# A change to a kernel

A Trainium2 kernel in Tile. Each change is traced through the code before it is run; then its result is given, and at the end why.

## The inputs

From the reference program:

~~~python
D_MODEL = 2048
BATCH = 1
SEQ = 256
DEPTH = 1
GRID_W = 64
N_MEM = 256
NA_HEADS = 8
NA_HEAD_DIM = 128
NA_MAX_ROWS = 8
NA_COLS = 16
RET_HEADS = 8
RET_QK_DIM = 128
RET_V_DIM = 256
RET_CHUNK = 128
ROPE_BASE = 10000.0
XA_HEADS = 4
XA_HEAD_DIM = 256
D_FF = 4 * D_MODEL
N_BRANCH = 3
EPS = 1e-6
NA_W = NA_HEADS * NA_HEAD_DIM
RET_QK_W = RET_HEADS * RET_QK_DIM
RET_V_W = RET_HEADS * RET_V_DIM
XA_W = XA_HEADS * XA_HEAD_DIM
IN_SPLITS = (NA_W, NA_W, NA_W, RET_QK_W, RET_QK_W, RET_V_W, RET_V_W, XA_W, D_MODEL, D_MODEL, D_MODEL)
D_IN = sum(IN_SPLITS)
kernel_name = 'hybrid_na_retention_memxattn_encoder'
_drawn_inputs = setup_inputs
def setup_inputs(seed: int = 0) -> dict:
    key = jax.random.key(seed)
    ks = jax.random.split(key, 24)
    f32 = jnp.float32
    def nrm(k, shape, scale):
        return jax.random.normal(k, shape, f32) * scale
    def gain(k, shape):
        return 1.0 + 0.02 * jax.random.normal(k, shape, f32)
    e = 5.0 + np.arange(RET_HEADS, dtype=np.float32)
    base_logit = jnp.asarray(np.log(np.power(2.0, e) - 1.0).astype(np.float32))
    return {
        'x': nrm(ks[0], (BATCH, SEQ, D_MODEL), 1.0),
        'mem': nrm(ks[1], (BATCH, N_MEM, D_MODEL), 1.0),
        'norm_mix_g': gain(ks[2], (DEPTH, D_MODEL)),
        'w_in': nrm(ks[3], (DEPTH, D_MODEL, D_IN), D_MODEL ** -0.5),
        'na_q_norm_g': gain(ks[4], (DEPTH, NA_HEAD_DIM)),
        'na_k_norm_g': gain(ks[5], (DEPTH, NA_HEAD_DIM)),
        'na_rpb': nrm(ks[6], (DEPTH, NA_HEADS, 2 * NA_MAX_ROWS - 1, 2 * NA_COLS - 1), 0.02),
        'ret_decay_logit_fwd': base_logit[None] + nrm(ks[7], (DEPTH, RET_HEADS), 0.01),
        'ret_decay_logit_bwd': base_logit[None] + nrm(ks[8], (DEPTH, RET_HEADS), 0.01),
        'ret_gn_g': gain(ks[9], (DEPTH, RET_V_W)),
        'mem_norm_g': gain(ks[10], (DEPTH, D_MODEL)),
        'w_mem_kv': nrm(ks[11], (DEPTH, D_MODEL, 2 * XA_W), D_MODEL ** -0.5),
        'xa_q_norm_g': gain(ks[12], (DEPTH, XA_HEAD_DIM)),
        'xa_k_norm_g': gain(ks[13], (DEPTH, XA_HEAD_DIM)),
        'w_br_na': nrm(ks[14], (DEPTH, NA_W, D_MODEL), NA_W ** -0.5),
        'w_br_ret': nrm(ks[15], (DEPTH, RET_V_W, D_MODEL), RET_V_W ** -0.5),
        'w_br_mem': nrm(ks[16], (DEPTH, XA_W, D_MODEL), XA_W ** -0.5),
        'w_out': nrm(ks[17], (DEPTH, D_MODEL, D_MODEL), D_MODEL ** -0.5),
        'norm_ffn_g': gain(ks[18], (DEPTH, D_MODEL)),
        'w_ff1': nrm(ks[19], (DEPTH, D_MODEL, D_FF), D_MODEL ** -0.5),
        'w_ff2': nrm(ks[20], (DEPTH, D_FF, D_MODEL), D_FF ** -0.5),
    }
def setup_inputs(seed=0):
    import zlib
    import numpy as np
    out = dict(_drawn_inputs(seed))
    spreads = {}
    factors = {'norm_mix_g': 3.82,
     'na_q_norm_g': 113.234,
     'na_k_norm_g': 35.403,
     'na_rpb': 200.0,
     'ret_gn_g': 22.584,
     'mem_norm_g': 21.984,
     'xa_q_norm_g': 21.981,
     'xa_k_norm_g': 8.0,
     'norm_ffn_g': 12.071}
    for name, (base, spread) in spreads.items():
        noise = np.random.default_rng([zlib.crc32(name.encode()), seed]).standard_normal(out[name].shape)
        drawn = base * np.exp(spread * noise) if base else spread * noise
        out[name] = __import__('jax').numpy.asarray(drawn.astype(out[name].dtype))
    for name, factor in factors.items():
        out[name] = (out[name] * factor).astype(out[name].dtype)
    return out
~~~

## The kernel

This version passes the check below. Parts that the changes do not touch are left out, as marked.

~~~python
import math
from contextlib import ExitStack
import numpy as np
from numpy.lib.stride_tricks import sliding_window_view
import concourse.bass as bass
import concourse.tile as tile
from concourse import mybir
from concourse.masks import make_identity
from concourse._compat import with_exitstack
F32 = mybir.dt.float32
F32R = mybir.dt.float32r
AF = mybir.ActivationFunctionType
ALU = mybir.AluOpType
AX = mybir.AxisListType
P = 128
D = 2048
S = 256
NT = S // P
KT = D // P
CW = 512
UK = 2
DFF = 4 * D
GRID_W = 64
NA_H, NA_D = 8, 128
RET_H, RET_QK, RET_V = 8, 128, 256
XA_H, XA_D = 4, 256
EPS = 1e-6
GAINS = [("g_mix", KT), ("g_ffn", KT), ("g_mem", KT), ("g_gn", KT), ("ret_logits", 2 * RET_H),
         ("gq", 1), ("gk", 1), ("gxq", 2), ("gxk", 2)]
TABLES = [("mask", S), ("cos", NT * 64), ("sin", NT * 64), ("dist_f", 3 * P), ("dist_b", 3 * P)]
class Task:
    def __init__(self, gen, after=()):
        self.gen = gen
        self.after = list(after)
        self.done = False
        self.want, self.not_before = None, 0
    def ready(self, now):
        return now >= self.not_before and all(a.done for a in self.after)
    def step(self, now):
        try:
            want = next(self.gen)
        except StopIteration:
            self.done = True
            return
        self.want, delay = want if want is not None else (None, 1)
        self.not_before = now + delay
@with_exitstack
def encoder_layer(ctx: ExitStack, tc: tile.TileContext, a, out):
    nc = tc.nc
    const = ctx.enter_context(tc.tile_pool(name="const", bufs=1))
    wp = ctx.enter_context(tc.tile_pool(name="wp", bufs=4))
    qp = ctx.enter_context(tc.tile_pool(name="qp", bufs=30))
    wk = ctx.enter_context(tc.tile_pool(name="wk", bufs=12))
    st = ctx.enter_context(tc.tile_pool(name="st", bufs=4))
    ps_m = ctx.enter_context(tc.tile_pool(name="ps_m", bufs=2, space=bass.MemoryType.PSUM))
    ps_t = ctx.enter_context(tc.tile_pool(name="ps_t", bufs=2, space=bass.MemoryType.PSUM))
    ps_s = ctx.enter_context(tc.tile_pool(name="ps_s", bufs=2, space=bass.MemoryType.PSUM))
    f = lambda t: t.bitcast(F32)
    def load_pack(name, parts, after=None):
        t = const.tile([P, sum(w for _, w in parts)], F32, name=f"c_{name}")
        if after is not None:
# ... lines 62 to 68 left out
    cst = load_pack("gains", GAINS)
    warm = const.tile([P, 1], F32, name="warm")
    nc.vector.memset(warm, 0.0)
    nc.scalar.activation(warm, warm, AF.Copy)
    def split(hi, lo, src, scale=None):
        if scale is None:
            nc.scalar.activation(hi, src, AF.Copy)
            nc.vector.tensor_tensor(lo, src, f(hi), op=ALU.subtract)
        else:
            nc.scalar.activation(hi, src, AF.Copy, scale=scale)
            nc.vector.scalar_tensor_tensor(lo, src, scale, f(hi), op0=ALU.mult, op1=ALU.subtract)
    def mm3(o, lh, ll, rh, rl, start, stop):
        nc.tensor.matmul(o, lhsT=lh, rhs=rh, start=start, stop=False)
        nc.tensor.matmul(o, lhsT=lh, rhs=rl, start=False, stop=False)
        nc.tensor.matmul(o, lhsT=ll, rhs=rh, start=False, stop=stop)
    def t2(name, dt=F32):
        return wk.tile([P, NT, S], dt, name=name, tag="t2")
    def t2f(name):
        return t2(name).rearrange("p t s -> p (t s)")
    def quad(name, dt=F32R):
        return qp.tile([P, 4, S], dt, name=name, tag="quad")
    def quad_f(name):
        return quad(name, F32).rearrange("p a s -> p (a s)").rearrange("p (t c) -> p t c", t=NT)
    class Lhs:
        def __init__(self, name):
            self.name, self.q = name, {}
        def quads(self, i):
            if i not in self.q:
                self.q[i] = [quad(f"{self.name}{i}_{x}") for x in ("hi", "lo")]
            return self.q[i]
# ... lines 99 to 111 stand in the diff
        u = st.tile([P, 8], F32, name="rs_u")
        y0 = st.tile([P, 8], F32, name="rs_y0")
        t = st.tile([P, 8], F32, name="rs_t")
        y = st.tile([P, 8], F32, name="rs_y") if dst is None else dst
        nc.gpsimd.tensor_scalar(u[:, :n], ss, 1.0 / count, EPS, op0=ALU.mult, op1=ALU.add)
        nc.gpsimd.tensor_tensor(y0[:, :n], u[:, :n], neg_half[:, :n], op=ALU.pow)
        nc.vector.tensor_tensor(t[:, :n], y0[:, :n], y0[:, :n], op=ALU.mult)
        nc.vector.tensor_tensor(t[:, :n], t[:, :n], u[:, :n], op=ALU.mult)
        nc.vector.tensor_scalar(t[:, :n], t[:, :n], -0.5, 1.5, op0=ALU.mult, op1=ALU.add)
        nc.vector.tensor_tensor(y[:, :n], y0[:, :n], t[:, :n], op=ALU.mult)
        return y
    hT = Lhs("hT")
    r_x = const.tile([P, 8], F32, name="r_x")
    r_m = const.tile([P, 8], F32, name="r_m")
    def load_T(src, k0, n=UK):
        xt = t2("xt_in")
        for j in range(0, UK, n):
            nc.sync.dma_start(xt[:, j:j + n, :], src[:, k0 + j:k0 + j + n, :])
        return xt
    def split_T(dst, xt, g, k0):
        for j in range(UK):
            split(*dst.at(k0 + j), xt[:, j, :], g[:, k0 + j:k0 + j + 1])
    def stats_task(src, dst):
        nh = D // CW
        ss = const.tile([P, NT, nh], F32, name=f"ss_{src.tensor.name}")
        for h in range(nh):
            for t in range(NT):
                xx = wk.tile([P, CW], F32, name="x_in", bufs=1)
                nc.sync.dma_start(xx, src[t * P:(t + 1) * P, h * CW:(h + 1) * CW])
                yield
                nc.scalar.activation(xx, xx, AF.Square, accum_out=ss[:, t, h:h + 1])
        s2 = st.tile([P, NT], F32, name="s2")
        nc.vector.tensor_reduce(s2, ss, axis=AX.X, op=ALU.add)
        rsqrt_mean(s2, NT, D, dst)
    tasks = []
    def spawn(gen, after=()):
        t = Task(gen, after)
        tasks.append(t)
        return t
    def run_tasks(now, n=2):
        given = set()
        for t in list(tasks):
            if n == 0:
                break
            if t.ready(now) and t.want not in given:
                if t.want is not None:
                    given.add(t.want)
                t.step(now)
                n -= 1
# ... lines 161 to 179 stand in the diff
        for j, s in enumerate(parts(i)):
            nc.sync.dma_start(raw[:, s], w[u][:, s])
# ... lines 182 to 189 stand in the diff
        raw = raws.pop(i)
        hi = wp.tile([P, UK, CW], F32R, name="w_hi")
        lo = wp.tile([P, UK, CW], F32R, name="w_lo")
        for s in parts(i):
# ... lines 194 to 222 stand in the diff
    def transposes(src, blocks):
        pt = ps_t.tile([P, 4, P], F32, name="pt")
        for j, b in enumerate(blocks):
            nc.tensor.transpose(pt[:, j, :], src[:, b * P:(b + 1) * P], ident)
        return pt
    def new_T(name):
        return [quad(f"{name}_{x}") for x in ("hi", "lo")]
    def normed_T(acc, r, width, gains, dstT):
        nh = CW // width
        raw = []
        for t in range(NT):
            q = t2f("qraw")
            nc.scalar.activation(q, acc[t], AF.Copy)
            raw.append(q)
        def go():
            yield None, 1 if len(units_done) > KT else 5
            ssq = st.tile([P, NT, 4], F32, name="ssq")
            for t in range(NT):
                sq = t2f("junk")
                nc.scalar.activation(sq, raw[t], AF.Square, scale=r[:, t:t + 1])
                nc.vector.tensor_reduce(ssq[:, t, :nh], sq.rearrange("p (h d) -> p h d", h=nh), axis=AX.X, op=ALU.add)
                yield
            ssv = ssq[:, :, :nh] if nh == 4 else ssq[:, :, 0:nh]
            if nh == 4:
                y = rsqrt_mean(ssq.rearrange("p t h -> p (t h)"), NT * nh, width)
                ys = [y[:, t * nh:(t + 1) * nh] for t in range(NT)]
            else:
                ys = []
                for t in range(NT):
                    ys.append(rsqrt_mean(ssv[:, t, :], nh, width))
            for t in range(NT):
                nc.vector.tensor_scalar_mul(ys[t][:, :nh], ys[t][:, :nh], r[:, t:t + 1])
                rv = raw[t].rearrange("p (h d) -> p h d", h=nh)
                nc.vector.tensor_tensor(
                    rv, rv, ys[t][:, :nh].unsqueeze(2).broadcast_to([P, nh, width]), op=ALU.mult)
            yield "pt", 4
            for t in range(NT):
                pt = transposes(raw[t], range(4))
                for js, g in gains:
                    split(dstT[0][:, js, t * P:(t + 1) * P], dstT[1][:, js, t * P:(t + 1) * P],
                          pt[:, js, :], g)
                if t == 0:
                    yield "pt", 1
        return go()
    def new_v():
        return [quad(f"v_{x}").rearrange("p a s -> p (a s)").rearrange("p (t c) -> p t c", t=NT)
                for x in ("hi", "lo")]
    def evac_v(acc, r, v):
        for t in range(NT):
            split(v[0][:, t, :], v[1][:, t, :], acc[t], r[:, t:t + 1])
    def transposed_split(e):
        pt = ps_t.tile([P, 2, S], F32, name="pt")
        for qt in range(NT):
            for kt in range(NT):
                nc.tensor.transpose(pt[:, kt, qt * P:(qt + 1) * P], e[:, qt, kt * P:(kt + 1) * P], ident)
        pT = [t2(f"pT_{x}", F32R) for x in ("hi", "lo")]
        split(pT[0], pT[1], pt)
        return pT
    def softmax_rows(e, src, m):
        nm = st.tile([P, 1], F32, name="nm")
        nc.vector.tensor_scalar_mul(nm, m, -1.0)
        sm = st.tile([P, 1], F32, name="sm", bufs=8)
        nc.scalar.activation(e, src, AF.Exp, bias=nm, accum_out=sm)
        ri = st.tile([P, 1], F32, name="ri")
        nc.vector.reciprocal(ri, sm)
        nc.vector.tensor_scalar_mul(e, e, ri)
    na_env = {}
    def na_head(h, qkT, j, v, hv, oT):
        bias = t2("na_bias")
        nc.gpsimd.dma_start(bias, a["rpb"][h])
        yield None, 2
        nc.vector.tensor_tensor(bias, bias, cst["mask"].unsqueeze(1).broadcast_to([P, NT, S]), op=ALU.add)
        yield "ps", 2
        s = ps_s.tile([P, NT, S], F32, name="ps")
        for qt in range(NT):
            q = slice(qt * P, (qt + 1) * P)
            mm3(s[:, qt, :], qkT[0][:, j, q], qkT[1][:, j, q], qkT[0][:, 2 + j, :], qkT[1][:, 2 + j, :], True, True)
# ... lines 300 to 309 left out
        o = ps_s.tile([P, NT, S], F32, name="ps")
        for kt in range(NT):
# ... lines 312 to 316 left out
        s = ps_s.tile([P, NT, S], F32, name="ps")
# ... lines 318 to 330 left out
        o = ps_s.tile([P, NT, S], F32, name="ps")
# ... lines 332 to 337 left out
    def decay_task():
# ... lines 339 to 342 left out
        V = nc.vector
        V.scalar_tensor_tensor(ax, x, -1.0, x, op0=ALU.mult, op1=ALU.max)
        nc.scalar.activation(z, ax, AF.Exp, scale=-1.0)
        V.tensor_scalar(p_, z, 2.0, None, op0=ALU.add)
        V.reciprocal(p_, p_)
        V.tensor_tensor(s_, z, p_, op=ALU.mult)
        V.tensor_tensor(q, s_, s_, op=ALU.mult)
# ... lines 350 to 353 left out
        V.scalar_tensor_tensor(p_, p_, 1.0, s_, op0=ALU.add, op1=ALU.mult)
        V.tensor_scalar(lg, x, 0.0, None, op0=ALU.min)
# ... lines 356 to 367 left out
    def ret_qk(acc, dstT):
        rot = []
        for t in range(NT):
# ... lines 371 to 373 left out
            cos, sin = cst["cos"][:, t], cst["sin"][:, t]
# ... lines 375 to 377 left out
            nc.vector.scalar_tensor_tensor(
                q.rearrange("p (n d) -> p n d", d=64), acc[t].rearrange("p (n d) -> p n d", d=64),
                rt, cos.unsqueeze(1).broadcast_to([P, 8, 64]), op0=ALU.mult, op1=ALU.mult)
            nc.vector.scalar_tensor_tensor(bv[:, :, 0, :], av[:, :, 1, :], rt, sb4, op0=ALU.mult, op1=ALU.mult)
            nc.vector.scalar_tensor_tensor(bv[:, :, 1, :], av[:, :, 0, :], rt, sb4, op0=ALU.mult, op1=ALU.mult)
            qv = q.rearrange("p (n x d) -> p n x d", x=2, d=64)
            nc.vector.tensor_tensor(qv[:, :, 0, :], qv[:, :, 0, :], bv[:, :, 0, :], op=ALU.subtract)
            nc.vector.tensor_tensor(qv[:, :, 1, :], qv[:, :, 1, :], bv[:, :, 1, :], op=ALU.add)
            rot.append(q)
        def go():
            for t in range(NT):
                yield "pt", 2 - t
                pt = transposes(rot[t], range(4))
                split(dstT[0][:, :, t * P:(t + 1) * P], dstT[1][:, :, t * P:(t + 1) * P], pt)
        return go()
    def ret_head(h, j, qkT, v, gs, oT):
        Fd = na_env["Fd"]
        yield "ps", 2
        s = ps_s.tile([P, NT, S], F32, name="ps")
        for kt in range(NT):
            k = slice(kt * P, (kt + 1) * P)
            mm3(s[:, kt, :], qkT[0][:, 2 + j, k], qkT[1][:, 2 + j, k], qkT[0][:, j, :], qkT[1][:, j, :], True, True)
        pr = t2("pr")
        for kt in range(NT):
            nc.vector.tensor_tensor(pr[:, kt, :], s[:, kt, :], Fd[h][:, P * (1 - kt):P * (1 - kt) + S], op=ALU.mult)
        prT = [t2(f"prT_{x}", F32R) for x in ("hi", "lo")]
        split(prT[0], prT[1], pr)
        yield "ps", 2
        o = ps_s.tile([P, NT, S], F32, name="ps")
        c = slice(j * RET_V, (j + 1) * RET_V)
        for qt in range(NT):
            q = slice(qt * P, (qt + 1) * P)
            for kt in range(NT):
                mm3(o[:, qt, :], prT[0][:, kt, q], prT[1][:, kt, q], v[0][:, kt, c], v[1][:, kt, c],
                    kt == 0, kt == NT - 1)
# ... lines 413 to 417 left out
        rstd = rsqrt_mean(mv[:, :, 1], NT, 1)
        z = t2("z")
        for qt in range(NT):
            nc.vector.tensor_scalar(z[:, qt, :], o[:, qt, :], mv[:, qt, 0:1], rstd[:, qt:qt + 1],
                                    op0=ALU.subtract, op1=ALU.mult)
        nc.vector.tensor_tensor(z, z, gs[:, :, c], op=ALU.mult)
        yield "pt", 3
        pt = ps_t.tile([P, 2, S], F32, name="pt")
        for qt in range(NT):
            for et in range(2):
                nc.tensor.transpose(pt[:, et, qt * P:(qt + 1) * P], z[:, qt, et * P:(et + 1) * P], ident)
        for et in range(2):
            g = cst["g_gn"][:, 2 * h + et:2 * h + et + 1]
            split(*oT.at(2 * h + et), pt[:, et, :], g)
    def w_chunk(name, c):
        return a[name][c]
    def consts_task():
        make_identity(nc, ident)
        nc.vector.tensor_scalar_mul(cst["gq"], cst["gq"], NA_D ** -0.5)
        nc.vector.tensor_scalar_mul(cst["gxq"], cst["gxq"], XA_D ** -0.5)
        yield None, 14
        cst.update(load_pack("tables", TABLES, r_x[:, 0:1]))
        for n in ("cos", "sin"):
            cst[n] = cst[n].rearrange("p (t d) -> p t d", t=NT)
    spawn(consts_task())
    spawn(stats_task(a["x"], r_x))
    memT = Lhs("memT")
    def mem_task():
        xt = []
        for k in range(0, KT + 2 * UK, UK):
            if k < KT:
                xt.append(load_T(a["memT"], k))
# ... lines 450 to 457 stand in the diff
        wi[0] += 1
        return w_chunk("w_in", c)
    for g in range(2):
        st_g = {"tasks": [], "T": []}
        def done_qk(acc, st_g=st_g):
            T = new_T("na_qkT")
            st_g["T"].append(T)
            st_g["tasks"].append(spawn(normed_T(acc, r_x, NA_D, [
                (slice(0, 2), cst["gq"][:, 0:1]), (slice(2, 4), cst["gk"][:, 0:1])], T)))
        def done_v(acc, st_g=st_g, g=g):
            v = new_v()
            evac_v(acc, r_x, v)
            for hh in range(4):
                spawn(na_head(4 * g + hh, st_g["T"][hh // 2], hh % 2, v, hh, env["oT_na"]),
                      [st_g["tasks"][hh // 2]])
        chunk(win(), hT, KT, done_qk)
        chunk(win(), hT, KT, done_qk)
        chunk(win(), hT, KT, done_v)
    for g in range(2):
        st_g = {}
        def done_k(acc, st_g=st_g):
            st_g["k"] = new_T("xa_kT")
            st_g["tk"] = spawn(normed_T(acc, r_m, XA_D, [
                (slice(dt, 4, 2), cst["gxk"][:, dt:dt + 1]) for dt in range(2)], st_g["k"]))
        def done_v(acc, st_g=st_g):
            st_g["v"] = new_v()
            evac_v(acc, r_m, st_g["v"])
        def done_q(acc, st_g=st_g, g=g):
            st_g["q"] = new_T("xa_qT")
            tq = spawn(normed_T(acc, r_x, XA_D, [
                (slice(dt, 4, 2), cst["gxq"][:, dt:dt + 1]) for dt in range(2)], st_g["q"]))
            for j in range(2):
                spawn(xa_head(2 * g + j, st_g["q"], st_g["k"], st_g["v"], j, env["oT_mem"]), [tq, st_g["tk"]])
        chunk(w_chunk("w_mem_kv", 2 * g), memT, KT, done_k)
        chunk(w_chunk("w_mem_kv", 2 * g + 1), memT, KT, done_v)
        chunk(win(), hT, KT, done_q)
    def branch(wname, oT_key, nkt, first, last):
        for c in range(4):
            gate = {}
            def done_gate(acc, gate=gate):
                sg = quad_f("sg")
                for t in range(NT):
                    nc.scalar.activation(sg[:, t, :], acc[t], AF.Sigmoid, scale=r_x[:, t:t + 1])
                gate["sg"] = sg
            def done_br(acc, gate=gate, c=c):
                if first:
                    env["merged", c] = quad_f("merged")
                m = env["merged", c]
                for t in range(NT):
                    if first:
                        nc.vector.tensor_tensor(m[:, t, :], acc[t], gate["sg"][:, t, :], op=ALU.mult)
                    else:
                        tmp = t2f("junk")
                        nc.vector.tensor_tensor(tmp, acc[t], gate["sg"][:, t, :], op=ALU.mult)
                        nc.vector.tensor_tensor(m[:, t, :], m[:, t, :], tmp, op=ALU.add)
                if last:
                    def go():
                        for t in range(NT):
                            yield "pt", 2 - t
                            pt = transposes(m[:, t, :], range(4))
                            split(*env["mT"].at(4 * c, 4, slice(t * P, (t + 1) * P)), pt)
                    spawn(go())
            chunk(win(), hT, KT, done_gate)
            chunk(w_chunk(wname, c), env[oT_key], nkt, done_br)
    branch("w_br_na", "oT_na", 8, True, False)
    branch("w_br_mem", "oT_mem", 8, False, False)
    for g in range(4):
        st_g = {}
        def done_qk(acc, st_g=st_g):
            st_g["T"] = new_T("ret_qkT")
            st_g["t"] = spawn(ret_qk(acc, st_g["T"]))
        def done_v(acc, st_g=st_g):
            st_g["v"] = new_v()
            evac_v(acc, r_x, st_g["v"])
        def done_g(acc, st_g=st_g, g=g):
            gs = quad_f("gs")
            for t in range(NT):
                nc.scalar.activation(gs[:, t, :], acc[t], AF.Sigmoid, scale=r_x[:, t:t + 1])
                nc.vector.scalar_tensor_tensor(gs[:, t, :], acc[t], r_x[:, t:t + 1], gs[:, t, :],
                                               op0=ALU.mult, op1=ALU.mult)
            for j in range(2):
                spawn(ret_head(2 * g + j, j, st_g["T"], st_g["v"], gs, env["oT_ret"]), [st_g["t"]])
        chunk(win(), hT, KT, done_qk)
        chunk(win(), hT, KT, done_v)
# ... lines 542 to 548 stand in the diff
            for t in range(NT):
                nc.vector.tensor_tensor(x1[:, t, :], acc[t], x1[:, t, :], op=ALU.add)
            def go():
                for t in range(NT):
                    junk = t2f("junk")
                    nc.scalar.activation(junk, x1[:, t, :], AF.Square, accum_out=ss2[:, t, c:c + 1])
# ... lines 555 to 562 stand in the diff
                    for t in range(NT):
                        for j in range(2):
                            k = 4 * c + 2 * jj + j
# ... lines 566 to 604 stand in the diff
            do_split(i)
# ... lines 606 to 611 stand in the diff
            spawn(mem_task())
        if i == 100:
            spawn(decay_task())
        if i == u_out - 4:
            for c in range(4):
                env["x1", c] = quad_f("x1")
                nc.gpsimd.dma_start(env["x1", c],
                                    a["x"][:, c * CW:(c + 1) * CW].rearrange("(t p) d -> p t d", p=P))
        do_mm(i)
        units_done.append(i)
        run_tasks(i)
    i = n_units
    while tasks:
        run_tasks(i)
        i += 1
def _cols():
    na_w, rq_w, rv_w, xa_w = NA_H * NA_D, RET_H * RET_QK, RET_H * RET_V, XA_H * XA_D
    o = np.cumsum([0, na_w, na_w, na_w, rq_w, rq_w, rv_w, rv_w, xa_w, D, D, D])
    na_q, na_k, na_v, rq, rk, rv, rg, xq, g_na, g_ret, g_mem = o[:11]
    out = []
    def add(s, n):
        out.append(np.arange(s, s + n))
    for g in range(2):
        for p in range(2):
            h = 4 * g + 2 * p
            add(na_q + h * NA_D, 2 * NA_D)
            add(na_k + h * NA_D, 2 * NA_D)
        add(na_v + 4 * g * NA_D, 4 * NA_D)
    add(xq, xa_w)
    add(g_na, D)
    add(g_mem, D)
    for g in range(4):
        add(rq + 2 * g * RET_QK, 2 * RET_QK)
        add(rk + 2 * g * RET_QK, 2 * RET_QK)
        add(rv + 2 * g * RET_V, 2 * RET_V)
        add(rg + 2 * g * RET_V, 2 * RET_V)
    add(g_ret, D)
    return np.concatenate(out)
def _mem_cols():
    xa_w = XA_H * XA_D
    out = []
    for g in range(2):
        for s in (0, xa_w):
            out.append(np.arange(s + g * CW, s + (g + 1) * CW))
    return np.concatenate(out)
def _tiles(w, split_rows=1, uk=UK, cw=CW):
    k, n = w.shape
    kk = k // split_rows
    w = w.reshape(split_rows, kk // (uk * P), uk, P, n // cw, cw)
    w = w.transpose(0, 4, 1, 3, 2, 5)
    return np.ascontiguousarray(w).reshape(split_rows * (n // cw), kk // (uk * P), P, uk * cw)
def kernel(**inputs):
# ... lines 664 to 668 left out
    half = RET_QK // 2
    inv = np.power(f32(10000.0), -np.arange(half, dtype=f32) / f32(half))
    ang = np.arange(S, dtype=f32)[:, None] * inv[None, :]
    tok = lambda t: np.ascontiguousarray(t.reshape(NT, P, -1).transpose(1, 0, 2))
    colT = lambda t: np.ascontiguousarray(t.reshape(-1, P).T)
    xT = lambda t: np.ascontiguousarray(t.T.reshape(KT, P, S).transpose(1, 0, 2))
    c = np.arange(GRID_W)
    cs = np.clip(c - 8, 0, GRID_W - 16)
    ok = (c[None, :] >= cs[:, None]) & (c[None, :] < cs[:, None] + 16)
    mask = np.where(ok, f32(0), f32(-1e30))
    dist = np.arange(3 * P, dtype=f32)[None, :] - P - np.arange(P, dtype=f32)[:, None]
    rpb = sliding_window_view(
        np.pad(v["na_rpb"][0][:, 4:11], ((0, 0), (0, 0), (GRID_W - 16, GRID_W - 16))),
        GRID_W, axis=-1)[:, :, ::-1, :]
    bias = np.stack([rpb[:, 3 - r:7 - r].transpose(0, 2, 1, 3) for r in range(S // GRID_W)], axis=1)
    bias = bias.reshape(NA_H, NT, P, S).transpose(0, 2, 1, 3)
    arrays = {
        "x": v["x"][0], "mem": v["mem"][0],
        "xT": xT(v["x"][0]), "memT": xT(v["mem"][0]),
        "w_in": _tiles(v["w_in"][0][:, _cols()]),
# ... lines 689 to 695 stand in the diff
        "gxq": colT(v["xa_q_norm_g"][0]), "gxk": colT(v["xa_k_norm_g"][0]),
        "rpb": bias,
        "ret_logits": np.broadcast_to(
            np.concatenate([v["ret_decay_logit_fwd"][0], v["ret_decay_logit_bwd"][0]]), (P, 2 * RET_H)),
        "cos": tok(np.cos(ang).astype(f32)), "sin": tok(np.sin(ang).astype(f32)),
        "mask": np.tile(mask, (2, 4)),
        "dist_f": np.maximum(dist, f32(0)), "dist_b": np.maximum(-dist, f32(0)),
    }
    for name, parts in (("gains", GAINS), ("tables", TABLES)):
        arrays[name] = np.concatenate([arrays.pop(n).reshape(P, w) for n, w in parts], axis=1)
    arrays = {k: np.ascontiguousarray(x) for k, x in arrays.items()}
    nc = _bacc.Bacc("TRN2", target_bir_lowering=False, num_devices=1)
    aps = {k: nc.dram_tensor(f"in_{k}", x.shape, F32, kind="ExternalInput").ap() for k, x in arrays.items()}
    out = nc.dram_tensor("out_dram", (S, D), F32, kind="ExternalOutput").ap()
    with _tile.TileContext(nc) as tc:
        encoder_layer(tc, aps, out)
    r = _run(nc, [{f"in_{k}": x for k, x in arrays.items()}], core_ids=[0])
    return r.results[0]["out_dram"].reshape(1, S, D)
~~~

## The check

Each version is built for the chip and then run in the instruction-level simulator with its race detector on. The run must end, and the outputs must be finite and agree with the reference within bounds. A version can fail by a data race, a semaphore race, a deadlock, NaN or inf, wrong values, a read of memory that it has not written, or a refusal by the build. The simulator fills memory that was never written with NaN and refuses most reads of bytes that still belong to an earlier tile. Tile gives a tile its slot at its first write; tiles of one tag take their slots in the order in which the code first writes them, while other ready work may be reordered; a deadlock over slots is found when the kernel is built.

## Change 1, to the kernel above

~~~diff
--- before.py
+++ after.py
@@ -99,13 +99,6 @@
         def at(self, k, n=None, tok=slice(None)):
             ks = k % 4 if n is None else slice(k % 4, k % 4 + n)
             return [t[:, ks, tok] for t in self.quads(k // 4)]
-    class Rhs:
-        def __init__(self, name):
-            self.name, self.q = name, {}
-        def at(self, k):
-            if k // 2 not in self.q:
-                self.q[k // 2] = quad(f"{self.name}{k // 2}")
-            return self.q[k // 2][:, k % 2 * 2:k % 2 * 2 + 2, :]
     neg_half = const.tile([P, 8], F32, name="neg_half")
     nc.vector.memset(neg_half, -0.5)
     def rsqrt_mean(ss, n, count, dst=None):
@@ -161,19 +154,21 @@
                 if t.done:
                     tasks.remove(t)
     units = []
-    def chunk(w, x, nkt, done):
-        uk = UK if isinstance(x, Lhs) else 2 * UK
-        nu = nkt // uk
+    def chunk(w, x, nkt, done, to=None):
+        nu = nkt // UK
         state = {}
         for u in range(nu):
-            units.append((w, u, x, u * uk, u == 0, u == nu - 1, done, state))
+            (units if to is None else to).append((w, u, x, u * UK, u == 0, u == nu - 1, done, state))
+    class Product:
+        def __init__(self, mm, acts):
+            self.mm, self.acts = mm, acts
     units_done = []
     raws, splits, x_in = {}, {}, []
     def parts(i):
         n = 2 if i == 0 else 1
         return [slice(j * UK * CW // n, (j + 1) * UK * CW // n) for j in range(n)]
     def issue(i):
-        if i >= len(units):
+        if i >= len(units) or isinstance(units[i], Product):
             return
         w, u = units[i][0], units[i][1]
         raw = wp.tile([P, UK * CW], F32, name="raw", bufs=5)
@@ -182,8 +177,13 @@
             if j == 0 and i < KT // UK:
                 x_in.append(load_T(a["xT"], i * UK, 1 if i == 0 else UK))
         raws[i] = raw
+    def split_w(raw):
+        hi = wp.tile([P, UK, CW], F32R, name="w_hi")
+        lo = wp.tile([P, UK, CW], F32R, name="w_lo")
+        split(hi.rearrange("p k c -> p (k c)"), lo.rearrange("p k c -> p (k c)"), raw)
+        return hi, lo
     def do_split(i):
-        if i >= len(units):
+        if i >= len(units) or isinstance(units[i], Product):
             return
         if i < KT // UK:
             split_T(hT, x_in.pop(0), cst["g_mix"], i * UK)
@@ -194,29 +194,18 @@
             split(hi.rearrange("p k c -> p (k c)")[:, s], lo.rearrange("p k c -> p (k c)")[:, s], raw[:, s])
         splits[i] = (hi, lo)
     def do_mm(i):
+        if isinstance(units[i], Product):
+            units[i].mm()
+            return
         _, _, x, k0, first, last, done, state = units[i]
         if first:
             state["acc"] = [ps_m.tile([P, CW], F32, name=f"acc{t}") for t in range(NT)]
         hi, lo = splits.pop(i)
-        if isinstance(x, Lhs):
-            kts = [(k, t) for k in range(UK) for t in range(NT)]
-            for k, t in (sorted(kts, key=lambda kt: kt[1]) if last else kts):
-                mm3(state["acc"][t], *x.at(k0 + k, tok=slice(t * P, (t + 1) * P)),
-                    hi[:, k, :], lo[:, k, :],
-                    first and k == 0, last and k == UK - 1)
-        else:
-            for b in range(2):
-                acc = state["acc"][b].rearrange("p (x s) -> p x s", x=2)
-                for k in range(2 * UK):
-                    c = (k % 2) * S + b * P
-                    wh, wl = (t[:, k // 2, c:c + P] for t in (hi, lo))
-                    xs = x.at(k0 + k)
-                    end = last and k == 2 * UK - 1
-                    if end:
-                        nc.tensor.matmul(acc[:, 0, :], lhsT=wl, rhs=xs[:, 0, :], start=False, stop=False)
-                    nc.tensor.matmul(acc, lhsT=wh, rhs=xs, start=first and k == 0, stop=end)
-                    if not end:
-                        nc.tensor.matmul(acc[:, 0, :], lhsT=wl, rhs=xs[:, 0, :], start=False, stop=False)
+        kts = [(k, t) for k in range(UK) for t in range(NT)]
+        for k, t in (sorted(kts, key=lambda kt: kt[1]) if first or last else kts):
+            mm3(state["acc"][t], *x.at(k0 + k, tok=slice(t * P, (t + 1) * P)),
+                hi[:, k, :], lo[:, k, :],
+                first and k == 0, last and k == UK - 1)
         if last:
             done(state["acc"])
     ident = const.tile([P, P], F32, name="ident")
@@ -450,8 +439,8 @@
             if k >= 2 * UK:
                 split_T(memT, xt.pop(0), cst["g_mem"], k - 2 * UK)
             yield
-    env = {n: Lhs(n) for n in ("oT_na", "oT_mem", "oT_ret", "mT", "fT0", "fT1", "fT2", "fT3")}
-    env["h2T"] = Rhs("h2T")
+    NPAIR = DFF // (2 * CW)
+    env = {n: Lhs(n) for n in ["oT_na", "oT_mem", "oT_ret", "mT", "h2T"] + [f"fT{p}" for p in range(NPAIR)]}
     wi = [0]
     def win():
         c = wi[0]
@@ -542,7 +531,45 @@
         chunk(win(), hT, KT, done_g)
     branch("w_br_ret", "oT_ret", 16, False, True)
     ss2 = const.tile([P, NT, 4], F32, name="ss2")
-    r2 = const.tile([P, NT], F32, name="r2")
+    r2 = const.tile([P, 8], F32, name="r2")
+    forms = {}
+    def forms_task():
+        for n in ("A11", "A12", "A22", "S1", "S2", "S3", "S4"):
+            forms[n] = [quad(f"h2_{n}_{x}").rearrange("p a s -> p (a s)").rearrange("p (k s) -> p k s", s=P)
+                        for x in ("hi", "lo")]
+        def put(n, k, src):
+            split(*[t[:, k:k + 2, :] for t in forms[n]], src)
+        for b in range(4):
+            y = []
+            for half in range(2):
+                k = 8 * half + 2 * b
+                xn = t2("xn")
+                for t in range(NT):
+                    nc.scalar.activation(xn[:, t, :], env["x1", k // 4][:, t, (k % 4) * P:(k % 4 + 2) * P], AF.Copy,
+                                         scale=r2[:, t:t + 1])
+                yield "pt", 2
+                pt = ps_t.tile([P, 2, S], F32, name="pt")
+                for t in range(NT):
+                    for j in range(2):
+                        nc.tensor.transpose(pt[:, j, t * P:(t + 1) * P], xn[:, t, j * P:(j + 1) * P], ident)
+                yy = t2("h2y")
+                for j in range(2):
+                    nc.scalar.activation(yy[:, j, :], pt[:, j, :], AF.Copy, scale=cst["g_ffn"][:, k + j:k + j + 1])
+                y.append(yy)
+            a11, a21 = (y[0][:, :, t * P:(t + 1) * P] for t in range(NT))
+            a12, a22 = (y[1][:, :, t * P:(t + 1) * P] for t in range(NT))
+            for n, x in (("A11", a11), ("A12", a12), ("A22", a22)):
+                put(n, 2 * b, x)
+            yield
+            s12, s34 = (t2(n).rearrange("p a s -> p (a s)").rearrange("p (f k s) -> p f k s", f=2, k=2)
+                        for n in ("s12", "s34"))
+            V = nc.vector
+            for o, x0, x1, op in ((s12[:, 0], a22, a21, ALU.subtract), (s12[:, 1], a11, s12[:, 0], ALU.subtract),
+                                  (s34[:, 0], a11, a21, ALU.add), (s34[:, 1], a12, s12[:, 1], ALU.subtract)):
+                V.tensor_tensor(o, x0, x1, op=op)
+            for n, x in (("S1", s12[:, 0]), ("S2", s12[:, 1]), ("S3", s34[:, 0]), ("S4", s34[:, 1])):
+                put(n, 2 * b, x)
+            yield
     for c in range(4):
         def done_o(acc, c=c):
             x1 = env["x1", c]
@@ -555,8 +582,7 @@
                 if c == 3:
                     s = st.tile([P, NT], F32, name="s2")
                     nc.vector.tensor_reduce(s, ss2, axis=AX.X, op=ALU.add)
-                    nc.vector.tensor_scalar(s, s, 1.0 / D, EPS, op0=ALU.mult, op1=ALU.add)
-                    nc.vector.reciprocal(r2, s)
+                    rsqrt_mean(s, NT, D, r2)
                 for jj in range(2):
                     yield "pt", 2 - jj
                     pt = ps_t.tile([P, 2, S], F32, name="pt")
@@ -566,39 +592,163 @@
                             nc.tensor.transpose(pt[:, j, t * P:(t + 1) * P], x1[:, t, (k % 4) * P:(k % 4 + 1) * P], ident)
                     for j in range(2):
                         k = 4 * c + 2 * jj + j
-                        hl = env["h2T"].at(k)
-                        split(hl[:, 0, :], hl[:, 1, :], pt[:, j, :], cst["g_ffn"][:, k:k + 1])
+                        split(*env["h2T"].at(k), pt[:, j, :], cst["g_ffn"][:, k:k + 1])
+                if c == 3:
+                    yield None, 4
+                    spawn(forms_task())
             spawn(go())
         chunk(w_chunk("w_out", c), env["mT"], KT, done_o)
-    NQ = 4
-    for qd in range(NQ):
-        for c in range(8):
-            def done_f1(acc, c=c, qd=qd):
-                y = t2("ff1")
-                for b in range(2):
-                    ab = acc[b].rearrange("p (x s) -> p x s", x=2)
-                    nc.scalar.activation(y[:, b, :], ab[:, 1, :], AF.Copy)
-                    nc.vector.tensor_tensor(y[:, b, :], ab[:, 0, :], y[:, b, :], op=ALU.add)
-                nc.vector.scalar_tensor_tensor(y, y, 0.0, y, op0=ALU.max, op1=ALU.mult)
-                split(*env[f"fT{qd}"].at(2 * c, 2), y)
-            chunk(w_chunk("w_ff1", qd * 8 + c), env["h2T"], KT, done_f1)
+    def put_f(p, c, t, y, pt):
+        for j in range(4):
+            nc.tensor.transpose(pt[:, j, :], y[:, j * P:(j + 1) * P], ident)
+        split(*env[f"fT{p}"].at(4 * c, 4, slice(t * P, (t + 1) * P)), pt)
+    for c in range(2):
+        def done_f1(acc, c=c):
+            ys = []
+            for t in range(NT):
+                y = t2f("ff1")
+                nc.scalar.activation(y, acc[t], AF.Relu, scale=r2[:, t:t + 1])
+                ys.append(y)
+            def go():
+                for t in range(NT):
+                    nc.scalar.activation(ys[t], ys[t], AF.Square)
+                for t in range(NT):
+                    yield "pt", 1
+                    put_f(0, c, t, ys[t], ps_t.tile([P, 4, P], F32, name="pt"))
+            spawn(go())
+        chunk(w_chunk("w_ff1", c), env["h2T"], KT, done_f1)
+    ff2 = []
+    for p in range(NPAIR):
         for c in range(4):
-            def done_f2(acc, c=c, qd=qd):
+            def done_f2(acc, c=c, p=p):
                 x1 = env["x1", c]
                 for t in range(NT):
-                    last = qd == NQ - 1
+                    last = p == NPAIR - 1
                     n = 2 if last and c == 3 and t == NT - 1 else 1
                     for b in range(n):
                         bs = slice(b * CW // n, (b + 1) * CW // n)
-                        nc.vector.scalar_tensor_tensor(x1[:, t, bs], acc[t][:, bs], r2[:, t:t + 1], x1[:, t, bs],
-                                                       op0=ALU.mult, op1=ALU.add)
+                        nc.vector.tensor_tensor(x1[:, t, bs], acc[t][:, bs], x1[:, t, bs], op=ALU.add)
                         if last:
                             nc.sync.dma_start(out[t * P:(t + 1) * P, c * CW + bs.start:c * CW + bs.stop],
                                               x1[:, t, bs])
-            chunk(w_chunk("w_ff2", qd * 4 + c), env[f"fT{qd}"], KT, done_f2)
+            chunk(w_chunk("w_ff2", p * 4 + c), env[f"fT{p}"], 8, done_f2, ff2)
+    ring, bank = {}, {}
+    def open_rings():
+        for n in ("b1", "b2"):
+            ring[n] = [quad(f"{n}_{i}", F32).rearrange("p a s -> p (a s)") for i in range(2)]
+    def open_banks():
+        for n, pool, kw in (("X", ps_s, dict(name="ps")), ("M3", ps_s, dict(name="ps")), ("M5", ps_t, dict(name="pt")),
+                            ("M7", ps_t, dict(name="pt")), ("M6", ps_m, dict(name="acc0")),
+                            ("M4", ps_m, dict(name="acc1"))):
+            bank[n] = pool.tile([P, CW], F32, **kw)
+    def product(b, form, k, hl, start, stop):
+        hi, lo = hl
+        ah, al = forms[form]
+        for j in range(UK):
+            mm3(bank[b], ah[:, UK * k + j, :], al[:, UK * k + j, :], hi[:, j, :], lo[:, j, :],
+                start and j == 0, stop and j == UK - 1)
+    L_SPLIT, L_LOAD = 3, 5
+    def seven(p, out_units):
+        w1, w2 = w_chunk("w_ff1", 2 * p), w_chunk("w_ff1", 2 * p + 1)
+        V = nc.vector
+        e = {}
+        NK = 4
+        def raw_load(key, src):
+            e[key] = wp.tile([P, UK * CW], F32, name="raw", bufs=5)
+            nc.sync.dma_start(e[key], src)
+        def ring_load(n, k, src):
+            if not ring:
+                open_rings()
+            nc.sync.dma_start(ring[n][k % 2], src)
+        def ring_add(n, k, src):
+            nc.gpsimd.dma_start(ring[n][k % 2], src, accum_op=ALU.add)
+        def do(key, raw, add=None):
+            if add is not None:
+                V.tensor_tensor(raw, raw, add, op=ALU.add)
+            e[key] = split_w(raw)
+        def m1(k):
+            def mm():
+                if not bank:
+                    open_banks()
+                product("X", "A11", k, e.pop(("s1", k)), k == 0, k == NK - 1)
+                if k == NK - 1:
+                    e["u2"] = t2f("u2")
+                    nc.scalar.activation(e["u2"], bank["X"], AF.Copy)
+            return Product(mm, [(L_LOAD, lambda: raw_load(("r1", k), w1[k])),
+                                (L_SPLIT, lambda: do(("s1", k), e.pop(("r1", k))))])
+        def m2(k):
+            def mm():
+                product("X", "A12", k, e.pop(("s2", k)), False, k == NK - 1)
+                if k == NK - 1:
+                    y = e["c11"] = t2f("c11")
+                    nc.scalar.activation(y, bank["X"], AF.Relu)
+                    nc.scalar.activation(y, y, AF.Square)
+            return Product(mm, [(L_LOAD, lambda: raw_load(("r21", k), w1[NK + k])),
+                                (L_SPLIT, lambda: do(("s2", k), e[("r21", k)]))])
+        def m3(k):
+            def mm():
+                product("M3", "S4", k, e.pop(("s3", k)), k == 0, k == NK - 1)
+            return Product(mm, [(8, lambda: ring_load("b2", k, w2[NK + k])),
+                                (L_SPLIT, lambda: do(("s3", k), ring["b2"][k % 2]))])
+        def m5(k):
+            def mm():
+                product("M5", "S1", k, e.pop(("s5", k)), k == 0, k == NK - 1)
+            return Product(mm, [(12, lambda: ring_load("b1", k, w1[k])),
+                                (9, lambda: ring_add("b1", k, w2[k])),
+                                (L_SPLIT, lambda: do(("s5", k), ring["b1"][k % 2]))])
+        def m6(k):
+            def pre():
+                do(("s6", k), ring["b1"][k % 2], ring["b2"][k % 2])
+                ring_add("b2", k, w2[k])
+            def mm():
+                product("M6", "S2", k, e.pop(("s6", k)), k == 0, k == NK - 1)
+                if k == NK - 1:
+                    V.tensor_tensor(e["u2"], bank["M6"], e["u2"], op=ALU.subtract)
+                    e["c12"] = t2f("c12")
+                    V.tensor_tensor(e["c12"], bank["M5"], e["u2"], op=ALU.add)
+                    V.tensor_tensor(e["c12"], bank["M3"], e["c12"], op=ALU.add)
+            return Product(mm, [(L_SPLIT, pre)])
+        def m4(k):
+            def mm():
+                product("M4", "A22", k, e.pop(("s4", k)), k == 0, k == NK - 1)
+            return Product(mm, [(L_SPLIT, lambda: do(("s4", k), ring["b1"][k % 2], e.pop(("r21", k))))])
+        def m7(k):
+            def mm():
+                product("M7", "S3", k, e.pop(("s7", k)), k == 0, k == NK - 1)
+                if k == NK - 1:
+                    u3 = e["u2"]
+                    V.tensor_tensor(u3, u3, bank["M7"], op=ALU.subtract)
+                    e["c22"] = t2f("c22")
+                    V.tensor_tensor(e["c22"], bank["M5"], u3, op=ALU.add)
+                    V.tensor_tensor(u3, bank["M4"], u3, op=ALU.add)
+                    e["c21"] = u3
+                    spawn(out_task())
+            return Product(mm, [(L_SPLIT, lambda: do(("s7", k), ring["b2"][k % 2]))])
+        def out_task():
+            for n, scale in (("c12", 1.0), ("c21", 1.0), ("c22", -1.0)):
+                nc.scalar.activation(e[n], e[n], AF.Relu, scale=scale)
+                nc.scalar.activation(e[n], e[n], AF.Square)
+            for n, c, t, b in (("c11", 0, 0, "M6"), ("c12", 1, 0, "M3"), ("c21", 0, 1, "M7"), ("c22", 1, 1, "M5")):
+                yield None, 1
+                put_f(p, c, t, e[n], bank[b].rearrange("p (j s) -> p j s", j=4))
+        out_units += [m1(k) for k in range(NK)]
+        for k in range(NK):
+            out_units += [m3(k), m5(k)] + ([m7(k - 1)] if k else []) + [m6(k), m2(k), m4(k)]
+        out_units.append(m7(NK - 1))
+    LAG = 5
+    for p in range(1, NPAIR):
+        sv = []
+        seven(p, sv)
+        n = 16 - (LAG if p == 1 else 0)
+        for i, x in enumerate(sv):
+            units.append(x)
+            for _ in range((i + 1) * n // len(sv) - i * n // len(sv)):
+                units.append(ff2.pop(0))
+    units.extend(ff2)
     LOADS, SPLITS = 4, 2
     n_units = len(units)
-    u_out = n_units - 256 - 32
+    u_out = next(i for i, u in enumerate(units) if u[2] is env["mT"])
+    LEAD = 12
     for i in range(LOADS):
         issue(i)
         if i < SPLITS:
@@ -606,6 +756,11 @@
     for i in range(n_units):
         issue(i + LOADS)
         do_split(i + SPLITS)
+        for j in range(i, min(i + LEAD + 1, n_units)):
+            if isinstance(units[j], Product):
+                for lead, fn in units[j].acts:
+                    if lead == j - i:
+                        fn()
         if i == 20:
             spawn(stats_task(a["mem"], r_m))
         if i == 28:
@@ -689,7 +844,7 @@
         "w_mem_kv": _tiles(v["w_mem_kv"][0][:, _mem_cols()]),
         "w_br_na": _tiles(v["w_br_na"][0]), "w_br_mem": _tiles(v["w_br_mem"][0]),
         "w_br_ret": _tiles(v["w_br_ret"][0]), "w_out": _tiles(v["w_out"][0]),
-        "w_ff1": _tiles(v["w_ff1"][0], 1, 2 * UK, CW // 2), "w_ff2": _tiles(v["w_ff2"][0], 4),
+        "w_ff1": _tiles(v["w_ff1"][0]), "w_ff2": _tiles(v["w_ff2"][0], 8),
         "g_mix": colT(v["norm_mix_g"][0]), "g_mem": colT(v["mem_norm_g"][0]), "g_ffn": colT(v["norm_ffn_g"][0]),
         "g_gn": colT(v["ret_gn_g"][0]),
         "gq": colT(v["na_q_norm_g"][0]), "gk": colT(v["na_k_norm_g"][0]),
~~~

### Trace

1. The hunks, in order.
- `Rhs` is removed; `h2T` becomes an `Lhs` (tag `quad`, 8 slots as hi/lo pairs).
- `chunk` always uses `UK` and takes a list `to`. `Product` units are skipped by `issue` and `do_split`. `split_w` uses tags `w_hi`/`w_lo`.
- `do_mm` keeps only the `Lhs` path and sorts by t on first or last.
- `r2` grows to [P, 8]. `forms_task` writes 14 quads, using `t2` and `pt` tiles.
- `done_o` uses `rsqrt_mean` and spawns `forms_task` when c == 3.
- FF1 is two plain chunks, then `seven(p)` for p = 1..7. It uses six held PSUM banks, four ring quads, `raw` tiles and accumulating DMAs.
- FF2 units are interleaved, `u_out` is found by search, and `LEAD` = 12 drives the acts.
- The host tiling of `w_ff1` and `w_ff2` changes.

2. Removal of `Rhs`. Its only user was `env["h2T"]`, which is now an `Lhs`. `split(*env["h2T"].at(k), ...)` receives the two [P, S] views it needs, so this closes.

3. Host layouts. `_tiles(w_ff1)` gives 16 chunks of 8 units, each 1024 wide. `_tiles(w_ff2, 8)` gives 32 chunks of 4 units. `w_chunk("w_ff2", p * 4 + c)` peaks at 31 and `2 * p + 1` at 15. The unit counts agree: w_out 4 × 8 = 32, FF1 plain 2 × 8 = 16.

4. Timeline. Let O be `u_out`. w_out takes units O..O+31. FF1 chunk 0 takes O+32..O+39 and chunk 1 takes O+40..O+47. The first seven starts at O+48. `search u[2] is env["mT"]` stops before any `Product`, so subscripting is legal.

5. Is h2T ready for FF1? `done_o(3)` runs at O+31, and its `go` steps the same trip: stats, `r2`, then `yield "pt", 2`. At O+33 it writes k = 12, 13 and at O+34 k = 14, 15. FF1 reads k0 = 12 at O+38 and k0 = 14 at O+39. `r2` is written at O+31 and first read at O+39. Both close.

6. When does `forms_task` start? After O+34, `yield None, 4` holds until O+38, and there `spawn(forms_task())` runs. `run_tasks` iterates over `list(tasks)`, a copy, so the first step is at O+39.

7. Steps of `forms_task`. For b = 0:
- O+39: `xn`, then `yield "pt", 2`.
- O+41: transposes of half 0, `xn` of half 1, `yield "pt", 2`.
- O+43: transposes of half 1, then `put` of A11, A12, A22, then `yield`.
- O+44: S1..S4, then `yield`.
- O+45: b = 1 begins.

The period is 6 units, so the A forms of b are put at O+43+6b: 43, 49, 55, 61. The S forms come at 44, 50, 56, 62. Competition for "pt" cannot make this earlier. The form task is also ahead of the FF1 tasks in the list, so it loses nothing at O+41 or O+49.

8. Positions of the products for p = 1. n = 16 − 5 = 11 and `len(sv)` = 4 + 20 + 4 = 28. Entry i sits at O+48 + i + floor(11i/28). m1(0), m1(1), m1(2) are at O+48, O+49, O+50. An FF2 unit is at O+51, m1(3) at O+52, m3(0) at O+53, m5(0) at O+54, m6(0) at O+56, m2(0) at O+57, m3(1) at O+60, m7(0) at O+63.

9. Is A11 written when m1 reads it? `product("X", "A11", k, ...)` reads `ah[:, UK * k + j, :]`, columns 2k and 2k+1. These are written only by `split(*[t[:, k:k + 2, :] for t in forms[n]], src)` with k = 2b, so b = k.
- m1(0), O+48: written at O+43, good.
- m1(1), O+49: the put of b = 1 is in `run_tasks(O+49)`, and the loop body calls `do_mm(i)` before `run_tasks(i)`. The read is traced first.
- m1(2), O+50: the put is at O+55.
- m1(3), O+52: the put is at O+61.

Tile orders a traced read before a later traced write, so the matmul of m1(1) will not wait for the split. No other line writes these columns. The bytes in them are either never written or left by an earlier quad. This fault holds on every schedule.

10. Do other forms come late? m3(1) at O+60 reads S4 of b = 1, written at O+50. m2(0) reads A12 of b = 0 from O+43. m5(1) at O+61 reads S1 from O+50. These close; only the m1 run outpaces its producer.

11. Could the build stop first over quad slots? Near O+45 the live quads are at most x1 4, h2T 8, fT0 2, forms 14, b1 and b2 one each: 30 of 30. The next first write is fT0's second pair at O+48, and h2T's last read is at O+47, so 8 are free. Later x1 4, forms 14, rings 4 and two fT pairs of 4 give 30. fT0 ends within seven(2) before fT2 is first written. No cycle.

12. PSUM slots. X and M3 keep both `ps`, M5 and M7 both `pt`, M6 and M4 one slot each of `acc0` and `acc1`. M7 is first written at O+63, after the last `pt` of `forms_task` at O+61. M5 holds one from O+54, and the other `pt` slot serves the forms at 55, 59 and 61. FF2 chunks rotate through the one remaining slot of each acc tag. No deadlock.

13. `raw` and split slots. Around O+43 three raws are live of 5. `r21` lives from five units before m2 to m4's split, with few FF2 raws beside it. Split results exist for units i..i+3 at most, 4 of 4. Both close.

14. New operands. `ring_add` issues the accumulating DMA from gpsimd, the issuer that the Trainium skill's DMA page requires for accumulate. Its destination names each element once, and Tile waits on the earlier load. VectorE sums take at most one PSUM input each, e.g. `bank["M6"]` with `e["u2"]`. Legal.

15. x1 reuse. The first `done_f2` adds into x1[0] near O+62. `forms_task` reads x1[0] only for b = 0 and 1, done by O+47, so that update does not disturb it.

16. Weighing. Slots and operand rules appear to let the build through. The first fault met is m1(1) at O+49 reading columns 2 and 3 of A11 before any write, followed by m1(2) and m1(3). NaN or wrong values would only be its consequence. The forecast is a read of unwritten or foreign bytes.

Verdict before the run: it reads memory that it has not written, or goes out of bounds (chance of passing: 4 in 100).

### Result

The version read memory that it had not written, or went out of bounds.

~~~text
RuntimeError: Attempt to read data for sbuf tensor h2_A11_hi_9473 (id: 1725) accessed memory that's potentially conflicting with
  - oT_ret1_lo_6276 (line 89, id: 1181)
~~~

## Trying a fix

Step 9 holds: h2_A11_hi_9473 is A11's high quad, whose columns 2 and 3 m1(1) reads unwritten; oT_ret1_lo_6276 is the earlier quad's tile there. Every put must precede its product: spawning `forms_task` at O+34 with single-trip waits supplies that without moving products.

~~~diff
--- before.py
+++ after.py
@@ -548,5 +548,5 @@
                     nc.scalar.activation(xn[:, t, :], env["x1", k // 4][:, t, (k % 4) * P:(k % 4 + 2) * P], AF.Copy,
                                          scale=r2[:, t:t + 1])
-                yield "pt", 2
+                yield "pt", 1
                 pt = ps_t.tile([P, 2, S], F32, name="pt")
                 for t in range(NT):
@@ -595,5 +595,4 @@
                         split(*env["h2T"].at(k), pt[:, j, :], cst["g_ffn"][:, k:k + 1])
                 if c == 3:
-                    yield None, 4
                     spawn(forms_task())
             spawn(go())
~~~

The task first steps at O+35, so A forms come at O+37, 41, 45 and 49, before m1 at O+48, 49, 50 and 52; S forms end at O+50. Quads peak at 30 of 30, and fT0 finishes at O+51, before its first FF2 reads. Remaining risks are that exact quad count and X accumulating again after a closed group. A pass is likely. Chance of passing: 77 in 100.

The patched version stopped with an error in the simulator.

~~~text
RuntimeError: I-9982: start=False matmul into ps_9799 outside an open accumulation group in that PSUM bank (none started, already stopped, or the data belongs to another group): missing start=True?
~~~

### A second try, on top of the first

The first fault is gone: the run now reaches a matmul that fault hid. I-9982 is the start=False matmul, and ps_9799 is its PSUM tile, here `bank["X"]`. At O+52 m1(3) passes `k == NK - 1` as stop and closes X's group. Then m2(0) at O+57 passes start `False`; `mm3` forwards it for j = 0, so it accumulates into an already stopped group. The change's m2 line sets this off; the other five products start at k == 0. This repair gives m2 its own group and still adds the A11 sum. `u2` cannot serve, since m6(3) overwrites it before m2(3). A second copy of X, held in `c11` from m1(3), is added at m2(3). This avoids reading X inside an open group, which leaving out m1's stop would require.

~~~diff
--- before.py
+++ after.py
@@ -674,12 +674,15 @@
                     e["u2"] = t2f("u2")
                     nc.scalar.activation(e["u2"], bank["X"], AF.Copy)
+                    e["c11"] = t2f("c11")
+                    nc.scalar.activation(e["c11"], bank["X"], AF.Copy)
             return Product(mm, [(L_LOAD, lambda: raw_load(("r1", k), w1[k])),
                                 (L_SPLIT, lambda: do(("s1", k), e.pop(("r1", k))))])
         def m2(k):
             def mm():
-                product("X", "A12", k, e.pop(("s2", k)), False, k == NK - 1)
+                product("X", "A12", k, e.pop(("s2", k)), k == 0, k == NK - 1)
                 if k == NK - 1:
-                    y = e["c11"] = t2f("c11")
-                    nc.scalar.activation(y, bank["X"], AF.Relu)
+                    y = e["c11"]
+                    V.tensor_tensor(y, bank["X"], y, op=ALU.add)
+                    nc.scalar.activation(y, y, AF.Relu)
                     nc.scalar.activation(y, y, AF.Square)
             return Product(mm, [(L_LOAD, lambda: raw_load(("r21", k), w1[NK + k])),
~~~

Every group in X now starts at k == 0 and stops at k == 3, and c11 is still the A11 and A12 sum. The add takes one PSUM input. `c11` takes its `t2` slot earlier, after `forms_task` has ended at O+50; `u2`, `c11`, `c12` and `c22` need 4 of 12. The main risk is a later fault, in the rings' accumulating DMAs or the numbers, but the recounted product algebra closes. Chance of passing: 80 in 100.

The patched version passed the check.

The second run, with the first edit alone, got past the first fault; the passing run had both edits. No version was run on a chip. Putting each form before its product cures the first fault. It gives up the four-unit gap before `forms_task` and one of the two trips that each half waits for "pt"; moving the `m1` units later would also do. The `c11` edit gives up accumulation inside X. Two statements above need correcting. The first FF2 unit, at O+51, is traced before the put that finishes fT0 in that trip; it is safe because it reads only the first pair, already complete, and the second pair is first read at O+58. The products other than m2 number six, not five.

## Why change 1 failed

Tile orders conflicting accesses as the code traces them: in each trip `do_mm(i)` comes before `run_tasks(i)`, so a `put` in the same trip, as for m1(1), comes too late. For m1(2) and m1(3) the `put` comes five and nine trips after the read. Before the change the last stage used no forms.

On a chip, Tile's ordering would likewise keep the matmul's read before the later traced write, so stale retention data would be multiplied.

The second rule is the simulator's, shown by its message: in this kernel a matmul with `start=False` needs an open group in its bank. On the chip, by the Trainium skill's page "PSUM — Partial Sum Buffer", the last-matmul flag has no effect and ScalarE reads leave the written-bits alone. The sum in X would therefore likely have come out right there.

The trace in hindsight. The forecast was right, by the real cause. Step 9 decided it, resting on the unit counts of steps 6 to 8; its alternative "left by an earlier quad" is what the message showed. The builds getting through support the finding of no slot deadlock in steps 11 and 12. The trace named no second fault: step 12 counted the slots of bank X and did not follow its start and stop flags, which stopped the second run. The later products and the accumulating ring loads were settled only by the pass of the patched version.

To carry over. When a task stepped by a unit counter fills a tile in pieces for scheduled products, count the unit of every piece's write and read, not only the first, and note whether the loop issues products before it steps tasks. For each PSUM bank, also follow the start and stop flags from one product to the next.
